# A change to a kernel

A Trainium2 kernel in Tile. Each change is traced through the code before it is run; then its result is given, and at the end why.

## The inputs

From the reference program:

~~~python
D_MODEL = 2048
BATCH = 1
SEQ = 256
DEPTH = 1
MIX_WIDTH = D_MODEL
MLA_WIDTH = D_MODEL // 2
HGRN_WIDTH = MIX_WIDTH - MLA_WIDTH
MLA_HEADS = 8
MLA_V_DIM = MLA_WIDTH // MLA_HEADS
MLA_NOPE_DIM = 128
MLA_ROPE_DIM = 64
MLA_Q_RANK = D_MODEL // 4
MLA_KV_RANK = D_MODEL // 8
ROPE_BASE = 10000.0
Q_BLOCK = 128
HGRN_HEADS = 8
HGRN_KEY_DIM = 128
HGRN_VAL_DIM = HGRN_WIDTH // HGRN_HEADS
HGRN_QK_WIDTH = HGRN_HEADS * HGRN_KEY_DIM
HGRN_CHUNK = 64
D_FF = 4 * D_MODEL
NORM_EPS = 1e-6
N_MOD = 6
IN_WIDTH = MLA_Q_RANK + MLA_KV_RANK + MLA_ROPE_DIM + 3 * HGRN_QK_WIDTH + 2 * HGRN_WIDTH
GRID_W = 64
WIN_R = 8
WIN_C = 16
ATTN_HEADS = 8
HEAD_DIM = 128
D_ATTN = ATTN_HEADS * HEAD_DIM
D_CONV = D_MODEL // 2
CONV_WIDTH = 31
CONV_PAD = CONV_WIDTH // 2
D_FF_2 = -(-8 * D_MODEL // (3 * 256)) * 256
EPS = 1e-6
IN_SPLITS = [D_ATTN, D_ATTN, D_ATTN, D_CONV, D_CONV, D_MODEL, D_MODEL]
N_IN = sum(IN_SPLITS)
_drawn_inputs = setup_inputs
def setup_inputs(seed=0):
    out = dict(first_inputs(seed))
    for name, value in second_inputs(seed + 1).items():
        if name != "x":
            out[name + "_2"] = value
    return out
def setup_inputs(seed=0):
    import zlib
    import numpy as np
    out = dict(_drawn_inputs(seed))
    spreads = {}
    factors = {'post_mix_g': 2.77,
     'pre_mlp_g': 2.831,
     'post_mlp_g': 2.819,
     'q_norm_g': 8.0,
     'kv_norm_g': 5.683,
     'hgrn_norm_g': 12.739,
     'hgrn_lb_logits_fwd': 3.093,
     'hgrn_lb_logits_bwd': 3.414,
     'rpb_2': 2.677,
     'conv_ln_b_2': 3.74,
     'b_dw_2': 2.782}
    for name, (base, spread) in spreads.items():
        noise = np.random.default_rng([zlib.crc32(name.encode()), seed]).standard_normal(out[name].shape)
        drawn = base * np.exp(spread * noise) if base else spread * noise
        out[name] = __import__('jax').numpy.asarray(drawn.astype(out[name].dtype))
    for name, factor in factors.items():
        out[name] = (out[name] * factor).astype(out[name].dtype)
    return out
~~~

## The kernel

This version passes the check below. Parts that the changes do not touch are left out, as marked.

~~~python
from contextlib import ExitStack
import numpy as np
import concourse.bass as bass
import concourse.tile as tile
from concourse import mybir
from concourse._compat import with_exitstack
F32 = mybir.dt.float32
F32R = mybir.dt.float32r
U8 = mybir.dt.uint8
I32 = mybir.dt.int32
AF = mybir.ActivationFunctionType
ALU = mybir.AluOpType
AX = mybir.AxisListType
PSUM = bass.MemoryType.PSUM
P = 128
D = 2048
S = 256
KD = D // P
EPS = 1e-6
HEADS = 8
ROPE = 64
MLA_SCALE = 192.0 ** -0.5
NAT_SCALE = 128.0 ** -0.5
# ... lines 24 to 33 stand in the diff
_o = 0
for _n, _w in _LAYOUT:
# ... lines 36 to 38 left out
class Slots:
    def __init__(self, pool, n, dtype, name):
        self.free = [pool.tile([P, 1024], dtype, name=f"{name}{i}") for i in range(n)]
    def get(self, n=1):
        got, self.free = self.free[:n], self.free[n:]
        assert len(got) == n
        return got
    def put(self, *tiles):
        self.free.extend(tiles)
class Split:
    def __init__(self, hi, lo):
        self.hi, self.lo = hi, lo
    def at(self, k, a=0, n=S):
        c = (k % 4) * S + a
        return self.hi[k // 4][:, c:c + n], self.lo[k // 4][:, c:c + n]
    def bank(self, k, n=2):
        c = (k % 4) * S
        return tuple(t[k // 4][:, c:c + n * S].rearrange("p (k t) -> p k t", t=S)
                     for t in (self.hi, self.lo))
@with_exitstack
def body(ctx: ExitStack, tc: tile.TileContext, A: dict, out: bass.AP):
    nc = tc.nc
    pe, act, dve, sp = nc.tensor, nc.scalar, nc.vector, nc.sync
# ... lines 62 to 67 stand in the diff
    def nm(s):
        uid[0] += 1
        return f"{s}_{uid[0]}"
    def tmp(dtype=F32):
        return sm.tile([P, 512], dtype, tag="t", name=nm("t"), bufs=5)
    def stat(n=16):
        return sm.tile([P, 16], F32, tag="st", name=nm("st"), bufs=16)[:, :n]
    def bank():
        return mm.tile([P, 512], F32, tag="mm", name=nm("mm"))
    def axbank():
        return aux.tile([P, 512], F32, tag="aux", name=nm("aux"))
    RA = [ra_pool.tile([P, 1024], F32R, name=f"RA{i}") for i in range(8)]
    pk = const.tile([P, NPACK], F32, name="pk")
    sp.dma_start(pk, A["pack"])
    def col(name, i=0, n=None):
        a, b = OFF[name]
        return pk[:, a + i:(b if n is None else a + i + n)]
    ident = col("ident")
    ones = const.tile([P, P], F32, name="ones")
    dve.memset(ones, 1.0)
    eps = const.tile([P, 1], F32, name="eps")
    dve.memset(eps, EPS)
    cond = const.tile([P, KD, 32], F32, name="cond")
# ... lines 91 to 127 stand in the diff
        pe.matmul(ps, lhs[0], rhs[0], start=False, stop=stop, skip_group_check=skip)
    def unit_act(h, kpairs, srcs, evac, n=512, order="ab"):
        ps = [bank(), bank()]
        last = len(kpairs) - 1
        def one(i, w, half):
            for kk in range(2):
                k = 2 * kpairs[i] + kk
                mm3(ps[half][:, :n], h.at(k, half * P, P),
                    tuple(t[:, kk * n:(kk + 1) * n] for t in w),
                    i == 0 and kk == 0, i == last and kk == 1)
        if order == "ab":
            for i, src in enumerate(srcs):
                w = wload(src, 2 * n)
                for half in range(2):
                    one(i, w, half)
            for half in range(2):
                evac(half, ps[half][:, :n])
        else:
            ws = []
            for i, src in enumerate(srcs):
                ws.append(wload(src, 2 * n))
                one(i, ws[i], 0)
            evac(0, ps[0][:, :n])
            for i in range(len(srcs)):
                one(i, ws[i], 1)
            evac(1, ps[1][:, :n])
    def unit_wst(h, kpairs, srcs, evac):
        ps = [bank(), bank()]
        last = len(kpairs) - 1
        for i, src in enumerate(srcs):
# ... lines 158 to 172 left out
        unit_act(h, kpairs, srcs, ev, order="a_b")
# ... lines 174 to 186 left out
        act.activation(r, ss, AF.Sqrt, bias=eps, scale=1.0 / n)
        dve.reciprocal(r, r)
        return r
    def total(parts):
        s = stat(1)
        dve.tensor_reduce(s, parts, AX.X, ALU.add)
# ... lines 193 to 199 stand in the diff
            for kk in range(2):
                k = 2 * kp + kk
                w = raw[:, kk * 512:kk * 512 + 512]
                if on_pe:
                    c = 32 * (k % 4)
                    pe.matmul(ps[c:c + 32, :], cond[:, k, :], w, start=k < 4, stop=k >= 12,
                              skip_group_check=True)
                elif k == 0:
                    dve.tensor_scalar_mul(acc, w, cond[:, k, 0:1])
                else:
# ... lines 210 to 215 stand in the diff
            pe.matmul(cs[:, c:c + 1], acc[:, c * P:(c + 1) * P], ones[:, 0:1],
                      start=True, stop=True)
        m = mod[part][:, 4 * g:4 * g + 4]
        dve.tensor_add(m, cs[:, 0:4], col("bmod", 16 * part + 4 * g, 4))
        gain = {1: "pre_mix", 4: "pre_mlp", 2: "post_mix", 5: "post_mlp"}.get(part)
        if gain is not None:
            dve.scalar_tensor_tensor(m, m, 1.0 if part in (1, 4) else 0.0,
                                     col(gain, 4 * g, 4), ALU.add, ALU.mult)
# ... lines 224 to 237 stand in the diff
        j = tmp()
        if acc:
            dve.tensor_add(y, y, ps)
            act.activation(j, y, AF.Square, accum_out=ss[:, c:c + 1])
            dve.tensor_mul(y, y, gg)
# ... lines 243 to 283 stand in the diff
        nm_ = stat(2)
        dve.tensor_scalar_mul(nm_, mx, -scale)
        p = tmp().rearrange("p (b k) -> p b k", k=S)
        sums = stat(2)
        for b in range(2):
            act.activation(p[:, b], s[:, b], AF.Exp, bias=nm_[:, b:b + 1], scale=scale,
                           accum_out=sums[:, b:b + 1])
# ... lines 291 to 297 left out
        pt = tmp().rearrange("p (k q) -> p k q", q=S)
        act.copy(pt, pt_ps)
        o = axbank()[:, :S]
        for kt in range(2):
            pe.matmul(o, v[:, kt * 512 + vcols:kt * 512 + vcols + P], pt[:, kt],
# ... lines 303 to 322 stand in the diff
                           accum_out=ssx[half][:, j:j + 1])
        r = rstd_of(total(ssx[half]), D)
        for j in range(2):
            dve.tensor_scalar_mul(xs[half][j], xs[half][j], r)
    for c in range(8):
        ps = axbank()
        for j in range(2):
            for half in range(2):
# ... lines 331 to 338 stand in the diff
    dve.tensor_copy(pos, pos_i)
    cosn = const.tile([P, 2, 32], F32, name="cosn")
# ... lines 341 to 345 left out
    for mult in (2048.0, 1.0):
        dve.tensor_scalar(trn, ang, float(1.0 / (2.0 * np.pi * mult)), MAGIC, ALU.mult, ALU.add)
        dve.tensor_scalar_sub(trn, trn, MAGIC)
        for part in TWO_PI_PARTS:
# ... lines 350 to 359 left out
    lb = const.tile([P, 16], F32, name="lb")
# ... lines 361 to 368 left out
    dve.tensor_scalar(oml, lb, -1.0, 1.0, ALU.mult, ALU.add)
    masks = const.tile([P, 7, P], U8, name="masks")
    for a, n in ((0, 4), (4, 3)):
        t = tmp(I32)[:, :n * P].rearrange("p (l t) -> p l t", t=P)
        sp.dma_start(t, A["masks"][:, a:a + n])
# ... lines 374 to 393 stand in the diff
                if g == 0:
                    act.copy(dst, ps)
                else:
# ... lines 397 to 407 stand in the diff
        return bass.AP(tensor=base.tensor, offset=base.offset,
                       ap=[list(base.ap[0])] + [d for d in dims if d[1] > 1])
# ... lines 410 to 412 left out
        return bass.AP(tensor=base.tensor, offset=base.offset,
                       ap=[list(base.ap[0])] + [d for d in dims if d[1] > 1])
    def gla(g):
        q, ff, fb, v = acc[4 * g:4 * g + 4]
        KS, KP, QS, QP = K2[:, 0], K2[:, 1], Q2[:, 0], Q2[:, 1]
# ... lines 418 to 426 left out
        yield
        for hp in range(2):
            ps = axbank().rearrange("p (h b t) -> p h b t", h=2, b=2)
            for h in range(2):
                for b in range(2):
# ... lines 432 to 438 stand in the diff
        yield
        for lev in range(7):
# ... lines 441 to 445 left out
            for hp in range(2):
                ps = axbank().rearrange("p (h b t) -> p h b t", h=2, b=2)
                for h in range(2):
                    for b in range(2):
                        a = (2 * hp + h) * S + b * P
# ... lines 451 to 457 stand in the diff
                return t.rearrange("p (n u i) -> p n u i", u=2, i=B)
            def tot(t, u):
                return vw(t)[:, :, u, 0:1].broadcast_to([P, 512 // B, B])
            dve.tensor_mul(vw(QP)[:, :, 1], vw(QP)[:, :, 1], tot(ff, 0))
            dve.tensor_mul(vw(KS)[:, :, 0], vw(KS)[:, :, 0], tot(ff, 1))
            dve.tensor_mul(vw(QS)[:, :, 0], vw(QS)[:, :, 0], tot(fb, 1))
            dve.tensor_mul(vw(KP)[:, :, 1], vw(KP)[:, :, 1], tot(fb, 0))
            if B < 64:
                for t in (ff, fb):
# ... lines 467 to 488 stand in the diff
            dve.tensor_reduce(ssq, sq.rearrange("p (h e) -> p h e", e=P), AX.X, ALU.add)
            r = rstd_of(ssq, P)
            for h in range(4):
# ... lines 492 to 501 stand in the diff
            t = tok[half]
            j = tmp()
            ss = stat(1)
            act.activation(j[:, :width], t, AF.Square, accum_out=ss)
            r = rstd_of(ss, width)
# ... lines 507 to 520 left out
    def rope(dst1, dst2, x1, x2, cs, sn, n):
        t = tmp()
        shape = "p (h r) -> p h r"
        ta = t[:, :n].rearrange(shape, r=32)
        tb = t[:, 256:256 + n].rearrange(shape, r=32)
# ... lines 526 to 528 left out
        tc_ = u[:, :n].rearrange(shape, r=32)
        td = u[:, 256:256 + n].rearrange(shape, r=32)
        dve.tensor_mul(tc_, x1, sn)
        dve.tensor_mul(td, x2, cs)
        dve.tensor_sub(dst1, ta, tb)
# ... lines 534 to 551 stand in the diff
            x = kvl[:, b * 512 + 256:b * 512 + 320]
            for rep in range(2):
                if rep == 0:
                    rope(kr[:, b, 0:32].unsqueeze(1), kr[:, b, 32:64].unsqueeze(1),
                         x[:, 0:32].unsqueeze(1), x[:, 32:64].unsqueeze(1),
                         cosn[:, b].unsqueeze(1), sinn[:, b].unsqueeze(1), 32)
                else:
                    dve.tensor_copy(kr[:, b, 64:128], kr[:, b, 0:64])
        ps = axbank()
# ... lines 561 to 595 stand in the diff
                for b in range(2):
                    a = b * 512 + (2 * j + c) * P
# ... lines 598 to 630 stand in the diff
            for c in range(2):
                for b in range(2):
                    a = b * 512 + (2 * j + c) * P
                    pe.transpose(ps[:, c * S + b * P:c * S + b * P + P], hg[g][:, a:a + P], ident)
            hi, lo = hT.bank(8 + 4 * g + 2 * j)
            split(hi, lo, ps.rearrange("p (c t) -> p c t", t=S))
    for h in range(HEADS):
# ... lines 638 to 640 left out
        for b in range(2):
            pe.matmul(s[:, b], lat["qn"][h // 4][:, hc + b * P:hc + b * P + P],
                      lat["kn"][h // 4][:, hc:hc + S], start=True, stop=False)
            qa = (h // 2) * S + b * P
            pe.matmul(s[:, b], lat["qrT"][r0:r0 + ROPE, qa:qa + P], krT[r0:r0 + ROPE, :],
# ... lines 646 to 678 stand in the diff
                    y = chunk(Y[half], c)
                    if first:
                        act.copy(y, ps)
                    else:
                        dve.tensor_add(y, y, ps)
                unit_act(f, range(nkp), [w[c, kp0 + i] for i in range(nkp)], ev)
            return
        ws = {}
        ss = [stat(4), stat(4)]
        for half in range(2):
            for c in range(4):
                ps = bank()
                for i in range(nkp):
                    if half == 0:
                        ws[c, i] = wload(w[c, kp0 + i])
                    for kk in range(2):
                        k = 2 * i + kk
                        mm3(ps, f.at(k, half * P, P),
# ... lines 697 to 705 stand in the diff
        def ev(j, ps):
            r = tmp().rearrange("p (c t) -> p c t", t=S)
            act.activation(r, ps, AF.Relu)
            hi, lo = dst.bank(k0 + 2 * j)
            act.activation(hi, r, AF.Square)
            dve.tensor_mul(r, r, r)
            dve.tensor_sub(lo, r, hi.bitcast(F32))
        srcs = [A["w_up"][c, kp] for kp in range(8)]
        if first:
# ... lines 715 to 721 stand in the diff
            if n:
                for i in range(n):
                    up(c + i, sets[gi % 2], 4 * i, c + i == 0)
            if prev is not None:
# ... lines 726 to 738 stand in the diff
    Vt = [ma.tile([P, 1024], F32, name=f"V{i}") for i in range(2)]
# ... lines 740 to 746 stand in the diff
                 lambda half, ps, c=c: act.copy(Vt[c][:, half * 512:half * 512 + 512], ps),
# ... lines 748 to 754 stand in the diff
    dve.memset(zpad[:, :, 0:pad], 0.0)
    dve.memset(zpad[:, :, pad + S:], 0.0)
    for c in range(2):
        sg, = fs.get()
# ... lines 759 to 767 left out
    def conv():
# ... lines 769 to 779 left out
        ps = axbank()[:, :S]
# ... lines 781 to 786 left out
        ps = axbank()[:, :S]
# ... lines 788 to 798 left out
        act.activation(rs_, ps, AF.Sqrt, bias=eps, scale=1.0 / 1024)
        dve.reciprocal(rs_, rs_)
        for i in range(2):
            c3 = cv[i].rearrange("p (c t) -> p c t", t=S)
            dve.tensor_mul(c3, c3, rs_.unsqueeze(1).broadcast_to([P, 4, S]))
            for j in range(4):
                ct = 4 * i + j
                a = cv[i][:, j * S:(j + 1) * S]
                act.activation(a, a, AF.Silu, scale=col("ln_g", ct, 1), bias=col("ln_b", ct, 1))
            for j in range(2):
                hi, lo = cvT.bank(4 * i + 2 * j)
                split(hi, lo, cv[i][:, j * 512:j * 512 + 512].rearrange("p (c t) -> p c t", t=S))
# ... lines 811 to 829 stand in the diff
            pe.matmul(s_ps[:, b], qt[h // 4][:, hc + b * P:hc + b * P + P],
                      kt_[h // 4][:, hc:hc + S], start=True, stop=True)
        s = tmp().rearrange("p (b k) -> p b k", k=S)
        sp.dma_start(s, A["bias"][h])
        dve.scalar_tensor_tensor(s, s_ps, NAT_SCALE, s, ALU.mult, ALU.add)
# ... lines 835 to 849 stand in the diff
        def ev_g(j, ps, c=c):
# ... lines 851 to 857 stand in the diff
            a = sga[c][:, j * 512:j * 512 + 512].rearrange("p (c t) -> p c t", t=S)
            dve.tensor_mul(a, a, ps)
        def ev_c(j, ps, c=c):
            a = sga[c][:, j * 512:j * 512 + 512].rearrange("p (c t) -> p c t", t=S)
            b = sgb[c][:, j * 512:j * 512 + 512].rearrange("p (c t) -> p c t", t=S)
            dve.tensor_mul(b, b, ps)
            dve.tensor_add(a, a, b)
            hi, lo = mgT.bank(4 * c + 2 * j)
            split(hi, lo, a)
        unit_wst(atT, range(4), [A["w_attn_o_2"][c, kp] for kp in range(4)], ev_a)
        unit_wst(cvT, range(4), [A["w_conv_o_2"][c, kp] for kp in range(4)], ev_c)
# ... lines 869 to 882 stand in the diff
        gt, = gslots.get()
        def ev_g(j, ps):
            act.activation(gt[:, j * 512:j * 512 + 512].rearrange("p (c t) -> p c t", t=S),
                           ps, AF.Silu)
        def ev_u(j, ps):
            a = gt[:, j * 512:j * 512 + 512].rearrange("p (c t) -> p c t", t=S)
            dve.tensor_mul(a, a, ps)
            hi, lo = dst.bank(k0 + 2 * j)
            split(hi, lo, a)
        for c_, ev in ((c, ev_g), (11 + c, ev_u)):
            srcs = [A["w_gate_up_2"][c_, kp] for kp in range(8)]
            if first:
                unit_act_T(hF, range(8), srcs, ev)
# ... lines 896 to 903 stand in the diff
    w = w.reshape(K // 256, 2, P, N // n, n).transpose(3, 0, 2, 1, 4)
    return np.ascontiguousarray(w).reshape(N // n, K // 256, P, 2 * n)
def _cols(v):
    return v.reshape(-1, P).T
# ... lines 908 to 928 left out
def _layout(v):
    w_in = v["w_in"][0]
    o = np.cumsum([0, 512, 256, 64, 1024, 1024, 1024, 1024, 1024])
    col = lambda i, a=0, n=None: np.arange(o[i] + a, o[i + 1] if n is None else o[i] + a + n)
# ... lines 933 to 939 left out
    lbl = np.concatenate([v["hgrn_lb_logits_fwd"].reshape(2, HEADS, P),
                          v["hgrn_lb_logits_bwd"].reshape(2, HEADS, P)], axis=1)
    pack = {
        "ident": np.eye(P, dtype=np.float32),
        "c": _cols(v["c"][0]),
# ... lines 945 to 952 stand in the diff
        "b_dw": _cols(v["b_dw_2"][0]),
        "ln_g": _cols(v["conv_ln_g_2"][0]), "ln_b": _cols(v["conv_ln_b_2"][0]),
        "inv_freq": np.broadcast_to(_inv_freq(), (P, 32)),
    }
    w_kv = np.concatenate([w_in[:, 512:768], w_in[:, 768:832]], axis=1)
    return {
        "x": v["x"][0],
        "positions": np.ascontiguousarray(v["positions"][0].reshape(2, P).T),
# ... lines 961 to 966 stand in the diff
        "w_uq": _tiles(v["w_uq"][0][:, np.concatenate([uq[:, :128].ravel(), uq[:, 128:].ravel()])]),
        "w_ukv": _tiles(v["w_ukv"][0][:, np.concatenate([ukv[:, :128].ravel(),
                                                         ukv[:, 128:].ravel()])]),
        "w_out": _tiles(v["w_out"][0]),
        "w_up": _tiles(v["w_up"][0]),
        "w_down": _tiles(v["w_down"][0]),
# ... lines 973 to 976 left out
        "w_out_2": _tiles(v["w_out_2"][0]),
        "w_gate_up_2": _tiles(v["w_gate_up_2"][0]),
        "w_down_2": _tiles(v["w_down_2"][0]),
    }
def kernel(**inputs):
# ... lines 982 to 986 left out
    for name, a in laid.items():
        a = np.ascontiguousarray(a)
        arrays[f"in_{name}_dram"] = a
        aps[name] = nc.dram_tensor(f"in_{name}_dram", a.shape, mybir.dt.from_np(a.dtype),
                                   kind="ExternalInput").ap()
# ... lines 992 to 996 left out
~~~

## The check

Each version is built for the chip and then run in the instruction-level simulator with its race detector on. The run must end, and the outputs must be finite and agree with the reference within bounds. A version can fail by a data race, a semaphore race, a deadlock, NaN or inf, wrong values, a read of memory that it has not written, or a refusal by the build. The simulator fills memory that was never written with NaN and refuses most reads of bytes that still belong to an earlier tile. Tile gives a tile its slot at its first write; tiles of one tag take their slots in the order in which the code first writes them, while other ready work may be reordered; a deadlock over slots is found when the kernel is built.

## Change 1, to the kernel above

~~~diff
--- before.py
+++ after.py
@@ -24,10 +24,14 @@
 TAPS = 31
 MAGIC = 12582912.0
 TWO_PI_PARTS = (6.25, 0.03125, 0.0019340515136719, 1.2556659146e-06)
+MOD_ON_PE = {(1, 0), (0, 0), (0, 1), (0, 2), (0, 3), 2}
+MOD_RATE = 1.3
+GLA_RATE = 0.52
+CONV_RATE = 0.4
 _LAYOUT = [
     ("ident", 128), ("c", 16), ("bmod", 96), ("pre_mix", 16), ("pre_mlp", 16),
-    ("post_mix", 16), ("post_mlp", 16), ("mix_pre2", 16), ("mix_post2", 16),
-    ("ffn_pre2", 16), ("ffn_post2", 16), ("q_g", 4), ("kv_g", 2), ("lb", 32),
+    ("post_mix", 16), ("post_mlp", 16), ("mix_pre2", 16),
+    ("ffn_pre2", 16), ("q_g", 4), ("kv_g", 2), ("lb", 32),
     ("w_dw", 8 * TAPS), ("b_dw", 8), ("ln_g", 8), ("ln_b", 8), ("inv_freq", 32),
 ]
 OFF = {}
@@ -62,6 +66,8 @@
     const = ctx.enter_context(tc.tile_pool(name="const", bufs=1))
     ra_pool = ctx.enter_context(tc.tile_pool(name="ra", bufs=1))
     sm = ctx.enter_context(tc.tile_pool(name="sm", bufs=1))
+    wp = ctx.enter_context(tc.tile_pool(name="wp", bufs=1))
+    dram = ctx.enter_context(tc.tile_pool(name="dram", bufs=1, space=bass.MemoryType.DRAM))
     mm = ctx.enter_context(tc.tile_pool(name="mm", bufs=4, space=PSUM))
     aux = ctx.enter_context(tc.tile_pool(name="aux", bufs=4, space=PSUM))
     uid = [0]
@@ -91,37 +97,50 @@
     dve.memset(cond, 0.0)
     act.activation(cond[:, :, 0:1], col("c").unsqueeze(2), AF.Silu)
     mod = [const.tile([P, KD], F32, name=f"mod{i}") for i in range(6)]
-    WP = {}
-    def open_weights(stack, raw, parts):
+    BASE = {"raw": 4, "hi": 4, "lo": 4}
+    more = {"pool": None, "raw": 0, "hi": 0, "lo": 0}
+    turn = {"raw": 0, "hi": 0, "lo": 0}
+    def more_weights(stack, raw, parts):
         pool = stack.enter_context(
-            tc.tile_pool(name=nm("wp"), bufs=1, reuse_waits="tile"))
-        WP.update(pool=pool, raw=raw, parts=parts)
+            tc.tile_pool(name=nm("wpx"), bufs=1, reuse_waits="tile"))
+        more.update(pool=pool, raw=raw, hi=parts, lo=parts)
+        stack.callback(lambda: more.update(pool=None, raw=0, hi=0, lo=0))
+    def wtile(kind, dtype):
+        i = turn[kind] % (BASE[kind] + more[kind])
+        turn[kind] += 1
+        if i < BASE[kind]:
+            return wp.tile([P, 1024], dtype, tag=kind, name=nm(kind), bufs=BASE[kind])
+        return more["pool"].tile([P, 1024], dtype, tag=kind, name=nm(kind), bufs=more[kind])
     def wraw(src, n=1024):
-        t = WP["pool"].tile([P, 1024], F32, tag="raw", name=nm("raw"), bufs=WP["raw"])
+        t = wtile("raw", F32)
         sp.dma_start(t[:, :n], src)
         return t
     def wload(src, n=1024):
         raw = wraw(src, n)
-        hi = WP["pool"].tile([P, 1024], F32R, tag="hi", name=nm("hi"), bufs=WP["parts"])
-        lo = WP["pool"].tile([P, 1024], F32R, tag="lo", name=nm("lo"), bufs=WP["parts"])
+        hi, lo = wtile("hi", F32R), wtile("lo", F32R)
         act.copy(hi[:, :n], raw[:, :n])
         dve.tensor_sub(lo[:, :n], raw[:, :n], hi[:, :n].bitcast(F32))
         background()
         return hi, lo
     bg = []
-    bg_rate = [1.0, 0.0]
+    def add_background(gen, rate):
+        job = [gen, rate, 0.0]
+        bg.append(job)
+        return job
     def background():
-        bg_rate[1] += bg_rate[0]
-        while bg and bg_rate[1] >= 1.0:
-            bg_rate[1] -= 1.0
-            if next(bg[0], "end") == "end":
-                bg.pop(0)
-        if not bg:
-            bg_rate[1] = 0.0
-    def drain_background(n=0):
-        while len(bg) > n:
-            if next(bg[0], "end") == "end":
-                bg.pop(0)
+        for job in list(bg):
+            job[2] += job[1]
+            while job[2] >= 1.0 and job in bg:
+                job[2] -= 1.0
+                if next(job[0], "end") == "end":
+                    bg.remove(job)
+    def finish_background(job):
+        while job in bg:
+            if next(job[0], "end") == "end":
+                bg.remove(job)
+    def chain(*gens):
+        for g in gens:
+            yield from g
     def mm3(ps, lhs, rhs, start, stop, skip=False):
         pe.matmul(ps, lhs[1], rhs[0], start=start, stop=False, skip_group_check=skip)
         pe.matmul(ps, lhs[0], rhs[1], start=False, stop=False, skip_group_check=skip)
@@ -193,7 +212,7 @@
         return s
     def mod_group(part, g, on_pe=True):
         src = A["w_mod"]
-        acc = sm.tile([P, 512], F32, tag="mod", name=nm("mod"), bufs=2)
+        acc = None if on_pe else sm.tile([P, 512], F32, tag="mod", name=nm("mod"), bufs=1)
         ps = axbank() if on_pe else None
         for kp in range(8):
             raw = wraw(src[part, g, kp])
@@ -210,6 +229,7 @@
                     dve.scalar_tensor_tensor(acc, w, cond[:, k, 0:1], acc, ALU.mult, ALU.add)
             yield
         if on_pe:
+            acc = tmp()
             act.copy(acc, ps)
         cs = axbank()
         for c in range(4):
@@ -224,14 +244,17 @@
     def mod_part(part, on_pe):
         for g in range(4):
             yield from mod_group(part, g, on_pe)
+    def rows_from(src, slots):
+        for j in range(2):
+            sp.dma_start(slots[j], src[j * 1024:(j + 1) * 1024].partition_broadcast(P))
     def rows_of(cols, slots):
-        for c in range(4):
-            ps = axbank()
-            for j in range(4):
-                d = sm.tile([P, P], F32, tag="diag", name=nm("diag"), bufs=2)
-                dve.tensor_scalar_mul(d, ident, cols[:, 4 * c + j:4 * c + j + 1])
-                pe.matmul(ps[:, j * P:(j + 1) * P], ones, d, start=True, stop=True)
-            act.copy(slots[c // 2][:, (c % 2) * 512:(c % 2) * 512 + 512], ps)
+        ps = axbank()
+        pe.transpose(ps[:KD, :P], cols, ident)
+        t = tmp()
+        act.copy(t[:KD, :P], ps[:KD, :P])
+        row = dram.tile([D], F32, name=nm("row"))
+        sp.dma_start(row.rearrange("(k p) -> k p", p=P), t[:KD, :P])
+        rows_from(row, slots)
     def chunk(tiles, c):
         return tiles[c // 2][:, (c % 2) * 512:(c % 2) * 512 + 512]
     def finish_chunk(ps, y, gg, ss, c, acc=False):
@@ -243,41 +266,53 @@
         else:
             act.activation(j, ps, AF.Square, accum_out=ss[:, c:c + 1])
             dve.tensor_mul(y, ps, gg)
-    def boundary(half, ys, ss, X, hT=None, G=None, Sh=None):
+    def load_x(src, half):
+        xs = []
+        for c in range(4):
+            t = late.tile([P, 512], F32, tag="x", name=nm("x"), bufs=4)
+            sp.dma_start(t, src[half * P:(half + 1) * P, c * 512:c * 512 + 512])
+            xs.append(t)
+        return xs
+    def boundary(half, ys, ss, x_src, x_dst, hT=None, G=None, Sh=None):
+        xs = load_x(x_src, half)
         r = rstd_of(total(ss), D)
         ss2 = stat(4)
         for c in range(4):
-            y, x = chunk(ys, c), chunk(X, c)
-            dve.scalar_tensor_tensor(x, y, r, x, ALU.mult, ALU.add)
-            if hT is None:
-                sp.dma_start(out[half * P:(half + 1) * P, c * 512:c * 512 + 512], x)
-            else:
-                act.activation(y, x, AF.Square, accum_out=ss2[:, c:c + 1])
+            y = chunk(ys, c)
+            dve.scalar_tensor_tensor(y, y, r, xs[c], ALU.mult, ALU.add)
+            sp.dma_start(x_dst[half * P:(half + 1) * P, c * 512:c * 512 + 512], y)
+            if hT is not None:
+                act.activation(xs[c], y, AF.Square, accum_out=ss2[:, c:c + 1])
         if hT is None:
             return
         r2 = rstd_of(total(ss2), D)
         for c in range(4):
-            y, x = chunk(ys, c), chunk(X, c)
-            dve.tensor_scalar_mul(y, x, r2)
+            y, xn = chunk(ys, c), tmp()
+            dve.tensor_scalar_mul(xn, y, r2)
             ps = axbank()
             for j in range(4):
-                pe.transpose(ps[:, j * P:(j + 1) * P], y[:, j * P:(j + 1) * P], ident)
-            for j in range(4):
-                k = 4 * c + j
-                hi, lo = hT.at(k, half * P, P)
-                p = ps[:, j * P:(j + 1) * P]
-                if Sh is None:
-                    act.activation(hi, p, AF.Copy, scale=G[:, k:k + 1])
-                    dve.scalar_tensor_tensor(lo, p, G[:, k:k + 1], hi.bitcast(F32),
-                                             ALU.mult, ALU.subtract)
-                else:
-                    affine_split(hi, lo, p, G[:, k:k + 1], Sh[:, k:k + 1])
-    def affine_split(hi, lo, src, g, s):
-        n = src.shape[-1]
-        act.activation(hi, src, AF.Identity, scale=g, bias=s)
-        t = sm.tile([P, S], F32, tag="aff", name=nm("aff"), bufs=2)[:, :n]
-        dve.tensor_scalar(t, src, g, s, ALU.mult, ALU.add)
-        dve.tensor_sub(lo, t, hi.bitcast(F32))
+                pe.transpose(ps[:, j * P:(j + 1) * P], xn[:, j * P:(j + 1) * P], ident)
+            hi, lo = (t.rearrange("p (k t) -> p k t", t=S)[:, :, half * P:half * P + P]
+                      for t in (hT.hi[c], hT.lo[c]))
+            affine_split(hi, lo, ps.rearrange("p (k t) -> p k t", t=P), G, Sh, 4 * c)
+    def affine_split(hi, lo, src, G, Sh, k0):
+        n, w = src.shape[1:]
+        t = None
+        if Sh is not None:
+            t = tmp()[:, :n * w].rearrange("p (k t) -> p k t", t=w)
+        for i in range(n):
+            g = G[:, k0 + i:k0 + i + 1]
+            if Sh is None:
+                act.activation(hi[:, i], src[:, i], AF.Copy, scale=g)
+                dve.scalar_tensor_tensor(lo[:, i], src[:, i], g, hi[:, i].bitcast(F32),
+                                         ALU.mult, ALU.subtract)
+            else:
+                act.activation(hi[:, i], src[:, i], AF.Identity, scale=g,
+                               bias=Sh[:, k0 + i:k0 + i + 1])
+                act.activation(t[:, i], src[:, i], AF.Identity, scale=g,
+                               bias=Sh[:, k0 + i:k0 + i + 1])
+        if Sh is not None:
+            dve.tensor_sub(lo, t, hi.bitcast(F32))
     def attend(s, v, vcols, hi, lo, scale):
         mx = stat(2)
         dve.tensor_reduce(mx, s, AX.X, ALU.max)
@@ -303,20 +338,30 @@
                       start=kt == 0, stop=kt == 1)
         split(hi, lo, o)
     m1 = ExitStack()
-    arena = m1.enter_context(tc.tile_pool(name="m1", bufs=1, side="right"))
-    K2 = arena.tile([P, 2, 1024], F32, name="K2")
-    Q2 = arena.tile([P, 2, 1024], F32, name="Q2")
-    A2 = arena.tile([P, 4, 2, 2, P], F32, name="A2")
-    fs = Slots(arena, 14, F32, "F")
-    rs = Slots(arena, 3, F32R, "R")
-    open_weights(m1, 4, 5)
+    att = Slots(m1.enter_context(tc.tile_pool(name="att", bufs=1, side="right")), 8, F32, "E")
+    fs = Slots(m1.enter_context(tc.tile_pool(name="fs", bufs=1, side="right")), 8, F32, "F")
+    ph = ExitStack()
+    more_weights(ph, 4, 3)
+    hT = Split(RA[:4], RA[4:])
+    xnT = [None] * 4
+    def prepare(g):
+        for part in (1, 0):
+            yield from mod_group(part, g, (part, g) in MOD_ON_PE)
+        hi, lo = hT.bank(4 * g, 4)
+        src = xnT[g].rearrange("p (k t) -> p k t", t=S)
+        for a in (0, 2):
+            affine_split(hi[:, a:a + 2], lo[:, a:a + 2], src[:, a:a + 2], mod[1], mod[0],
+                         4 * g + a)
+    first = prepare(0)
+    for _ in range(6):
+        next(first)
     x_in = A["x"]
-    xs = [fs.get(2), fs.get(2)]
+    xs = [att.get(2), att.get(2)]
     ssx = [stat(2), stat(2)]
     for half in range(2):
         for j in range(2):
             sp.dma_start(xs[half][j], x_in[half * P:(half + 1) * P, j * 1024:(j + 1) * 1024])
-    xnT = fs.get(4)
+    xnT[:] = att.get(4)
     for half in range(2):
         for j in range(2):
             act.activation(xnT[2 * half + j], xs[half][j], AF.Square,
@@ -331,8 +376,8 @@
                 k = 2 * c + j
                 pe.transpose(ps[:, j * S + half * P:j * S + half * P + P],
                              xs[half][k // 8][:, (k % 8) * P:(k % 8 + 1) * P], ident)
-        dve.tensor_copy(xnT[c // 2][:, (c % 2) * 512:(c % 2) * 512 + 512], ps)
-    fs.put(*xs[0], *xs[1])
+        act.copy(xnT[c // 2][:, (c % 2) * 512:(c % 2) * 512 + 512], ps)
+    att.put(*xs[0], *xs[1])
     pos_i = const.tile([P, 2], I32, name="pos_i")
     sp.dma_start(pos_i, A["positions"])
     pos = const.tile([P, 2], F32, name="pos")
@@ -374,20 +419,16 @@
         dve.tensor_copy(masks[:, a:a + n], t)
     ng_row = const.tile([P, P], F32, name="ng_row")
     sp.dma_start(ng_row, A["hgrn_norm_g"].partition_broadcast(P))
-    hT = Split(RA[:4], RA[4:])
     w_in = A["w_in"]
-    acc = [None] * 8
+    acc = fs.get(8)
+    job = add_background(first, 0.0)
     for g in range(4):
-        for part in (1, 0):
-            for _ in mod_group(part, g):
-                pass
-        for k in range(4 * g, 4 * g + 4):
-            hi, lo = hT.at(k)
-            affine_split(hi, lo, xnT[g][:, (k % 4) * S:(k % 4 + 1) * S],
-                         mod[1][:, k:k + 1], mod[0][:, k:k + 1])
+        finish_background(job)
+        if g < 3:
+            job = add_background(prepare(g + 1), 1.0)
+        else:
+            job = add_background(mod_part(2, 2 in MOD_ON_PE), MOD_RATE)
         for c in range(8):
-            if g == 0:
-                acc[c], = fs.get() if len(fs.free) else (None,)
             def ev(j, ps, c=c):
                 dst = acc[c][:, j * 512:j * 512 + 512]
                 ps = ps if len(ps.shape) == 2 else ps.rearrange("p c t -> p (c t)")
@@ -397,11 +438,15 @@
                     dve.tensor_add(dst, dst, ps)
             kps = [2 * g, 2 * g + 1]
             (unit_act if c % 4 == 3 else unit_wst)(hT, kps, [w_in[c, kp] for kp in kps], ev)
-    fs.put(*xnT)
-    bg_rate[0] = 1.4
-    bg.extend(mod_part(p, True) for p in (2, 4, 3))
-    hg = [None, None]
-    rec = [None, None]
+    att.put(*xnT)
+    gate_a = job
+    ph.close()
+    tl = m1.enter_context(tc.tile_pool(name="tl", bufs=1, side="right", reuse_waits="tile"))
+    K2 = tl.tile([P, 2, 1024], F32, name="K2")
+    Q2 = tl.tile([P, 2, 1024], F32, name="Q2")
+    A2 = tl.tile([P, 4, 2, P], F32, name="A2")
+    hg = [tl.tile([P, 1024], F32, name=f"hg{g}") for g in range(2)]
+    rs = Slots(tl, 3, F32R, "R")
     def combined(t, B):
         base = t[:, 0]
         dims = [[2 * B, 1024 // (2 * B)], [1024 + B, 2], [1, B]]
@@ -432,7 +477,7 @@
                     a = (2 * hp + h) * S + b * P
                     pe.matmul(ps[:, h, b], QP[:, a:a + P], q[:, a:a + P], start=True, stop=True)
             for b in range(2):
-                dve.tensor_mul(A2[:, 2 * hp:2 * hp + 2, b, b], ps[:, :, b],
+                dve.tensor_mul(A2[:, 2 * hp:2 * hp + 2, b], ps[:, :, b],
                                ident.unsqueeze(1).broadcast_to([P, 2, P]))
         dve.tensor_mul(QP, q, ff)
         dve.tensor_mul(QS, q, fb)
@@ -451,7 +496,7 @@
                         pe.matmul(ps[:, h, b], KC[:, a:a + P], combined_block(Q2, a, B),
                                   start=True, stop=True)
                 for b in range(2):
-                    dve.copy_predicated(A2[:, 2 * hp:2 * hp + 2, b, b],
+                    dve.copy_predicated(A2[:, 2 * hp:2 * hp + 2, b],
                                         masks[:, lev].unsqueeze(1).broadcast_to([P, 2, P]),
                                         ps[:, :, b])
             def vw(t):
@@ -467,22 +512,28 @@
                     w = vw(t)
                     dve.tensor_mul(w[:, :, 0, 0:1], w[:, :, 0, 0:1], w[:, :, 1, 0:1])
             yield
+        assert g in lat["hg"]
+        off = []
         for hp in range(2):
-            ps = axbank().rearrange("p (h b t) -> p h b t", h=2, b=2)
+            ps = axbank()
             for h in range(2):
-                a = (2 * hp + h) * S
-                pe.matmul(ps[:, h, 0], KS[:, a:a + P], QP[:, a + P:a + S], start=True, stop=True)
-                pe.matmul(ps[:, h, 1], KP[:, a + P:a + S], QS[:, a:a + P], start=True, stop=True)
-            act.copy(A2[:, 2 * hp:2 * hp + 2, 0, 1], ps[:, :, 0])
-            act.copy(A2[:, 2 * hp:2 * hp + 2, 1, 0], ps[:, :, 1])
-        yield
+                a, c = (2 * hp + h) * S, h * S
+                pe.matmul(ps[:, c:c + P], KS[:, a:a + P], QP[:, a + P:a + S],
+                          start=True, stop=True)
+                pe.matmul(ps[:, c + P:c + S], KP[:, a + P:a + S], QS[:, a:a + P],
+                          start=True, stop=True)
+            off.append(tmp())
+            act.copy(off[hp], ps)
         for tb in range(2):
             ps = axbank()
             for h in range(4):
-                for sb in range(2):
-                    pe.matmul(ps[:, h * P:(h + 1) * P], A2[:, h, sb, tb],
-                              v[:, sb * 512 + h * P:sb * 512 + (h + 1) * P],
-                              start=sb == 0, stop=sb == 1)
+                o = ps[:, h * P:(h + 1) * P]
+                a = (h % 2) * S + (0 if tb else P)
+                pe.matmul(o, off[h // 2][:, a:a + P],
+                          v[:, (1 - tb) * 512 + h * P:(1 - tb) * 512 + (h + 1) * P],
+                          start=True, stop=False)
+                pe.matmul(o, A2[:, h, tb], v[:, tb * 512 + h * P:tb * 512 + (h + 1) * P],
+                          start=False, stop=True)
             sq = tmp()
             act.activation(sq, ps, AF.Square)
             ssq = stat(4)
@@ -492,10 +543,8 @@
                 w = hg[g][:, tb * 512 + h * P:tb * 512 + (h + 1) * P]
                 dve.scalar_tensor_tensor(w, ps[:, h * P:(h + 1) * P], r[:, h:h + 1], w,
                                          ALU.mult, ALU.mult)
-            if tb == 1:
-                fs.put(q, ff, fb, v)
-            yield
-    lat = {}
+        yield
+    lat = {"hg": set()}
     def norm_T(tok, width, gname, hi, lo):
         n = width // P
         for half in range(2):
@@ -534,18 +583,15 @@
         dve.tensor_add(dst2, tc_, td)
     krT = const.tile([P, S], F32, name="krT")
     def tail():
-        ql, = fs.get()
-        kvl, = fs.get()
+        ql, kvl = att.get(2)
         def ev_q(half, ps):
             act.copy(ql[:, half * 512:half * 512 + 512], ps)
         def ev_kv(half, ps):
             act.copy(kvl[:, half * 512:half * 512 + 320], ps)
         unit_act(hT, range(8), [w_in[8, kp] for kp in range(8)], ev_q)
-        yield
-        qhi, qlo, kvs = rs.get(3)
+        lat["r"] = qhi, qlo, kvs = rs.get(3)
         norm_T([ql[:, :512], ql[:, 512:]], 512, "q_g", qhi, qlo)
         unit_act(hT, range(8), [A["w_in_kv"][kp] for kp in range(8)], ev_kv, n=320)
-        yield
         norm_T([kvl[:, :256], kvl[:, 512:768]], 256, "kv_g", kvs[:, :512], kvs[:, 512:])
         kr = tmp().rearrange("p (b r) -> p b r", b=2)
         for b in range(2):
@@ -561,35 +607,33 @@
         for b in range(2):
             pe.transpose(ps[:, b * P:(b + 1) * P], kr[:, b, 0:P], ident)
         act.copy(krT, ps[:, :S])
-        fs.put(ql, kvl)
-        for g in range(2):
-            hg[g], = fs.get()
-            def ev_hg(half, ps, g=g):
-                w = hg[g][:, half * 512:half * 512 + 512]
-                act.activation(w, ps, AF.Silu)
-                w = w.rearrange("p (h e) -> p h e", e=P)
-                dve.tensor_mul(w, w, ng_row.unsqueeze(1).broadcast_to([P, 4, P]))
-            unit_act(hT, range(8), [w_in[9 + g, kp] for kp in range(8)], ev_hg)
-            yield
+        att.put(ql, kvl)
+    def tail_hg(g):
+        def ev_hg(half, ps):
+            w = hg[g][:, half * 512:half * 512 + 512]
+            act.activation(w, ps, AF.Silu)
+            w = w.rearrange("p (h e) -> p h e", e=P)
+            dve.tensor_mul(w, w, ng_row.unsqueeze(1).broadcast_to([P, 4, P]))
+        unit_act(hT, range(8), [w_in[9 + g, kp] for kp in range(8)], ev_hg)
+        lat["hg"].add(g)
+    def up_latents():
+        qhi, qlo, kvs = lat["r"]
         qs = Split([qhi], [qlo])
         kvsp = Split([kvs[:, :512]], [kvs[:, 512:]])
-        lat["qn"], lat["kn"] = fs.get(2), fs.get(2)
-        lat["v"] = fs.get(2)
+        lat["qn"], lat["kn"], lat["v"] = att.get(2), att.get(2), att.get(2)
         for c in range(2):
             unit_wst(qs, range(2), [A["w_uq"][c, kp] for kp in range(2)],
                      lambda j, ps, c=c: act.copy(lat["qn"][c][:, j * 512:j * 512 + 512],
                                                  ps.rearrange("p c t -> p (c t)")))
-            yield
-        qr, = fs.get()
+        qr, = att.get()
         unit_act(qs, range(2), [A["w_uq"][2, kp] for kp in range(2)],
                  lambda half, ps: act.copy(qr[:, half * 512:half * 512 + 512], ps))
-        yield
         for b in range(2):
             x = qr[:, b * 512:b * 512 + 512].rearrange("p (h r) -> p h r", r=ROPE)
             cs = cosn[:, b].unsqueeze(1).broadcast_to([P, HEADS, 32])
             sn = sinn[:, b].unsqueeze(1).broadcast_to([P, HEADS, 32])
             rope(x[:, :, 0:32], x[:, :, 32:64], x[:, :, 0:32], x[:, :, 32:64], cs, sn, 256)
-        qrT, = fs.get()
+        qrT, = att.get()
         for j in range(2):
             ps = axbank()
             for c in range(2):
@@ -598,33 +642,23 @@
                     pe.transpose(ps[:, c * S + b * P:c * S + b * P + P], qr[:, a:a + P], ident)
             act.copy(qrT[:, j * 512:j * 512 + 512], ps)
         lat["qrT"] = qrT
-        fs.put(qr)
+        att.put(qr)
         for c in range(2):
             unit_wst(kvsp, range(1), [A["w_ukv"][c, 0]],
                      lambda j, ps, c=c: act.copy(lat["kn"][c][:, j * 512:j * 512 + 512],
                                                  ps.rearrange("p c t -> p (c t)")))
-            yield
         for c in range(2):
             unit_act(kvsp, range(1), [A["w_ukv"][2 + c, 0]],
                      lambda half, ps, c=c: act.copy(lat["v"][c][:, half * 512:half * 512 + 512],
                                                     ps))
-            yield
-    def chain(*gens):
-        for g in gens:
-            yield from g
-    t_gen = tail()
-    g_gen = chain(gla(0), gla(1))
-    for _ in range(4):
-        next(t_gen)
-        for _ in range(3):
-            next(g_gen)
-    t_done = g_done = False
-    while not (t_done and g_done):
-        if not t_done:
-            t_done = next(t_gen, "end") == "end"
-        for _ in range(2):
-            if not g_done:
-                g_done = next(g_gen, "end") == "end"
+    rec = add_background(chain(gla(0), gla(1)), GLA_RATE)
+    tail_hg(0)
+    tail()
+    tail_hg(1)
+    up_latents()
+    finish_background(rec)
+    late_mod = add_background(chain(mod_part(4, 4 in MOD_ON_PE), mod_part(3, 3 in MOD_ON_PE)),
+                              MOD_RATE)
     for g in range(2):
         for j in range(2):
             ps = axbank()
@@ -646,33 +680,34 @@
                       start=False, stop=True)
         hi, lo = hT.at(h)
         attend(s, lat["v"][h // 4], (h % 4) * P, hi, lo, MLA_SCALE)
-    drain_background()
     m1.close()
-    late = ctx.enter_context(tc.tile_pool(name="late", bufs=1, reuse_waits="tile"))
+    late = ctx.enter_context(
+        tc.tile_pool(name="late", bufs=1, side="right", reuse_waits="tile"))
     RB = [late.tile([P, 1024], F32R, name=f"RB{i}") for i in range(8)]
-    X = [[late.tile([P, 1024], F32, name=f"X{h}{j}") for j in range(2)] for h in range(2)]
+    x_mid = [dram.tile([S, D], F32, name=f"x{i}") for i in range(3)]
     ph = ExitStack()
-    open_weights(ph, 3, 8)
+    more_weights(ph, 2, 4)
     arena = ph.enter_context(tc.tile_pool(name="f1", bufs=1, side="right", reuse_waits="tile"))
     fs = Slots(arena, 6, F32, "Y")
     Y = [fs.get(2), fs.get(2)]
     GG = fs.get(2)
-    for half in range(2):
-        for j in range(2):
-            sp.dma_start(X[half][j], x_in[half * P:(half + 1) * P, j * 1024:(j + 1) * 1024])
+    finish_background(gate_a)
     rows_of(mod[2], GG)
-    def projection_out(w, h, korder, hT_next, G, Sh):
+    def projection_out(w, h, korder, x_src, x_dst, hT_next, G, Sh, before=None):
         ss = [stat(4), stat(4)]
         for c in range(4):
             def ev(half, ps, c=c):
                 finish_chunk(ps, chunk(Y[half], c), chunk(GG, c), ss[half], c)
                 if c == 3:
-                    boundary(half, Y[half], ss[half], X[half], hT_next, G, Sh)
+                    if half == 0 and before is not None:
+                        before()
+                    boundary(half, Y[half], ss[half], x_src, x_dst, hT_next, G, Sh)
             unit_act(h, korder, [w[c, kp] for kp in korder], ev,
                      order="a_b" if c == 3 else "ab")
     hF = Split(RB[:4], RB[4:])
-    projection_out(A["w_out"], hT, [4, 5, 6, 7, 0, 1, 2, 3], hF, mod[4], mod[3])
-    def down(w, f, kp0, nkp, first, last, hT_next=None, G=None):
+    projection_out(A["w_out"], hT, [4, 5, 6, 7, 0, 1, 2, 3], x_in, x_mid[0], hF, mod[4], mod[3],
+                   before=lambda: finish_background(late_mod))
+    def down(w, f, kp0, nkp, first, last, bound):
         if not last:
             for c in range(4):
                 def ev(half, ps, c=c):
@@ -697,9 +732,8 @@
                             tuple(t[:, kk * 512:(kk + 1) * 512] for t in ws[c, i]),
                             k == 0, k == 2 * nkp - 1)
                 finish_chunk(ps, chunk(Y[half], c), chunk(GG, c), ss[half], c, acc=True)
-            boundary(half, Y[half], ss[half], X[half], hT_next, G)
-    bg_rate[0] = 0.5
-    bg.append(mod_part(5, False))
+            boundary(half, Y[half], ss[half], *bound)
+    gate_m = add_background(mod_part(5, False), 0.5)
     sets = [Split(RA[0:2], RA[2:4]), Split(RA[4:6], RA[6:8])]
     ngroup = [2] * 7 + [1, 1]
     def up1(c, dst, k0, first):
@@ -715,7 +749,7 @@
             unit_act_T(hF, range(8), srcs, ev)
         else:
             unit_wst(hF, range(8), srcs, ev)
-    def ffn(ngroup, up, w_down, hT_next, G):
+    def ffn(ngroup, up, w_down, bound, before_last):
         c = 0
         prev = None
         for gi, n in enumerate(ngroup + [0]):
@@ -726,13 +760,14 @@
                 pg, pc, pn = prev
                 last = pg == len(ngroup) - 1
                 if last:
-                    drain_background()
-                    last_gain()
-                down(w_down, sets[pg % 2], 2 * pc, 2 * pn, pg == 0, last, hT_next, G)
+                    before_last()
+                down(w_down, sets[pg % 2], 2 * pc, 2 * pn, pg == 0, last, bound)
             prev = (gi, c, n)
             c += n
-    last_gain = lambda: rows_of(mod[5], GG)
-    ffn(ngroup, up1, A["w_down"], hF, col("mix_pre2"))
+    def gain_m():
+        finish_background(gate_m)
+        rows_of(mod[5], GG)
+    ffn(ngroup, up1, A["w_down"], (x_mid[0], x_mid[1], hF, col("mix_pre2")), gain_m)
     ph.close()
     mx = ExitStack()
     ma = mx.enter_context(tc.tile_pool(name="m2a", bufs=1, side="right", reuse_waits="tile"))
@@ -740,7 +775,7 @@
     zpad = ma.tile([P, 8, S + TAPS - 1], F32, name="zpad")
     cv = [ma.tile([P, 1024], F32, name=f"cv{i}") for i in range(2)]
     ph = ExitStack()
-    open_weights(ph, 2, 8)
+    more_weights(ph, 0, 4)
     w2 = A["w_in_2"]
     for c in range(2):
         unit_act(hF, range(8), [w2[4 + c, kp] for kp in range(8)],
@@ -748,7 +783,6 @@
                  order="a_b" if c == 0 else "ab")
     ph.close()
     ph = ExitStack()
-    open_weights(ph, 3, 3)
     mb = ph.enter_context(tc.tile_pool(name="m2b", bufs=1, side="right", reuse_waits="tile"))
     fs = Slots(mb, 9, F32, "M")
     pad = (TAPS - 1) // 2
@@ -811,19 +845,18 @@
             yield
     atT = Split(RA[0:2], RA[2:4])
     cvT = Split(RA[4:6], RA[6:8])
-    conv_gen = conv()
-    def step_conv(n):
-        for _ in range(n):
-            if next(conv_gen, "end") == "end":
-                return
+    conv_job = add_background(conv(), CONV_RATE)
     qt, kt_ = fs.get(2), fs.get(2)
     for dst, c0 in ((qt, 0), (kt_, 2)):
         for c in range(2):
             unit_wst(hF, range(8), [w2[c0 + c, kp] for kp in range(8)],
                      lambda j, ps, dst=dst, c=c: act.copy(dst[c][:, j * 512:j * 512 + 512],
                                                           ps.rearrange("p c t -> p (c t)")))
-            step_conv(4)
-    def nat(h):
+    def nat():
+        for h in range(HEADS):
+            nat_head(h)
+            yield
+    def nat_head(h):
         s_ps = axbank().rearrange("p (b k) -> p b k", k=S)
         hc = (h % 4) * S
         for b in range(2):
@@ -835,15 +868,13 @@
         hi, lo = atT.at(h)
         attend(s, Vt[h // 4], (h % 4) * P, hi, lo, 1.0)
     sga = fs.get(4)
-    sgb = None
+    nat_job = add_background(nat(), 0.3)
     for c in range(4):
         def ev_g(j, ps, c=c):
             act.activation(sga[c][:, j * 512:j * 512 + 512].rearrange("p (c t) -> p c t", t=S),
                            ps, AF.Sigmoid)
         unit_wst(hF, range(8), [w2[10 + c, kp] for kp in range(8)], ev_g)
-        nat(2 * c)
-        nat(2 * c + 1)
-        step_conv(8)
+    finish_background(nat_job)
     fs.put(*qt, *kt_)
     sgb = fs.get(4)
     for c in range(4):
@@ -851,7 +882,7 @@
             act.activation(sgb[c][:, j * 512:j * 512 + 512].rearrange("p (c t) -> p c t", t=S),
                            ps, AF.Sigmoid)
         unit_wst(hF, range(8), [w2[14 + c, kp] for kp in range(8)], ev_g)
-        step_conv(1000)
+    finish_background(conv_job)
     mgT = Split(RB[:4], RB[4:])
     for c in range(4):
         def ev_a(j, ps, c=c):
@@ -869,14 +900,14 @@
     ph.close()
     mx.close()
     ph = ExitStack()
-    open_weights(ph, 2, 8)
+    more_weights(ph, 1, 4)
     arena = ph.enter_context(tc.tile_pool(name="f2", bufs=1, side="right", reuse_waits="tile"))
     fs = Slots(arena, 7, F32, "Y")
     Y = [fs.get(2), fs.get(2)]
     GG = fs.get(2)
-    rows_of(col("mix_post2"), GG)
+    rows_from(A["mix_post_g_2"], GG)
     hF = Split(RA[:4], RA[4:])
-    projection_out(A["w_out_2"], mgT, range(8), hF, col("ffn_pre2"), None)
+    projection_out(A["w_out_2"], mgT, range(8), x_mid[1], x_mid[2], hF, col("ffn_pre2"), None)
     sets = [Split(RB[0:2], RB[2:4]), Split(RB[4:6], RB[6:8])]
     gslots = fs
     def up2(c, dst, k0, first):
@@ -896,8 +927,8 @@
             else:
                 unit_wst(hF, range(8), srcs, ev)
         gslots.put(gt)
-    last_gain = lambda: rows_of(col("ffn_post2"), GG)
-    ffn([2] * 5 + [1], up2, A["w_down_2"], None, None)
+    ffn([2] * 5 + [1], up2, A["w_down_2"], (x_mid[2], out),
+        lambda: rows_from(A["ffn_post_g_2"], GG))
     ph.close()
 def _tiles(w, n=512):
     K, N = w.shape
@@ -945,8 +976,7 @@
         "bmod": _cols(v["b_mod"][0]),
         "pre_mix": _cols(v["pre_mix_g"][0]), "post_mix": _cols(v["post_mix_g"][0]),
         "pre_mlp": _cols(v["pre_mlp_g"][0]), "post_mlp": _cols(v["post_mlp_g"][0]),
-        "mix_pre2": _cols(v["mix_pre_g_2"][0]), "mix_post2": _cols(v["mix_post_g_2"][0]),
-        "ffn_pre2": _cols(v["ffn_pre_g_2"][0]), "ffn_post2": _cols(v["ffn_post_g_2"][0]),
+        "mix_pre2": _cols(v["mix_pre_g_2"][0]), "ffn_pre2": _cols(v["ffn_pre_g_2"][0]),
         "q_g": _cols(v["q_norm_g"][0]), "kv_g": _cols(v["kv_norm_g"][0]),
         "lb": lbl.transpose(2, 0, 1).reshape(P, 32),
         "w_dw": v["w_dw_2"][0].reshape(TAPS, 8, P).transpose(2, 1, 0).reshape(P, 8 * TAPS),
@@ -961,6 +991,8 @@
         "pack": np.ascontiguousarray(np.concatenate([pack[n] for n, _ in _LAYOUT], axis=1)),
         "masks": _level_masks(),
         "hgrn_norm_g": v["hgrn_norm_g"][0],
+        "mix_post_g_2": v["mix_post_g_2"][0],
+        "ffn_post_g_2": v["ffn_post_g_2"][0],
         "w_mod": np.ascontiguousarray(w_mod).reshape(6, 4, 8, P, 1024),
         "w_in": _tiles(w_in[:, np.concatenate(order)]),
         "w_in_kv": _tiles(w_kv, 320)[0],
~~~

### Trace

1. The hunks, in order.
 - Constants: four rates and `MOD_ON_PE`; two 16-column pack entries go.
 - Pools: permanent `wp`, DRAM pool `dram`.
 - Weights: `wtile` rotates over `wp` plus an optional `wpx`; `bg` becomes a list of jobs with rates.
 - `mod_group`: `acc` has `bufs=1`, or `tmp()` on PE.
 - `rows_of`: transpose, DRAM `row`, broadcast load.
 - `boundary`: x goes through DRAM tiles `x_mid` and tag "x" (4 slots); `affine_split` takes several columns.
 - First mixer: `att`, `fs`, `wpx`, then `tl`; `prepare` runs as a background job.
 - `gla`: `A2` keeps only diagonal blocks; `off` holds the others in tag "t".
 - `tail` is split; `late` moves right; `projection_out`, `down` and `ffn` take bounds.
 - Second mixer: `conv` and `nat` become jobs.
 - Host: two new 1-D inputs.

2. Space, largest phases, bytes per partition.
 - First mixer: RA 32768, att 32768, fs 32768, wp 49152, `wpx` (4+3+3)·4096 = 40960; sum 188416.
 - `tl` replaces `wpx`: K2 8192, Q2 8192, A2 4096, hg 8192, rs 12288 = 40960, the same.
 - Late phase: RA 32768, wp 49152, RB 32768, x 8192, wpx 40960, Y 24576 = 188416. Last phase: wpx 36864 and Y 28672, again 188416.
 - `sm`: t 10240, st 1024, mod 2048 = 13312.
 - `const`: pack 678 words, about 2720; ones 512, cond 2048, mod 384, masks 896, ng_row 512, krT 1024, cosn and an equal sine table 512, the rest, on the printed lines alone, about 224: 8832.
 - Total 210560. The Trainium skill's SBUF page gives about 208 KiB usable, 212992. Fewer than some 2400 bytes remain; lines 341-345, 350-359 and 361-368 are left out, so this closes only on the printed tiles.
 - Second mixer: m2a 8192+9152+8192, m2b 36864; below the others. PSUM: 4+4 banks.

3. Does `wtile` deadlock where many parts stay live? Order "a_b" keeps all eight `ws` until half 1. In the late phase the hi count is 4+4 = 8; in the second mixer's first projection `more_weights(ph, 0, 4)` gives 8; in f2, 8. Eight consecutive turns cover i = 0..7, each once. The last `down` keeps 4·nkp parts with nkp = 2 (last group is 1): 8. The first mixer has 4+3, and its `unit_act` calls use order "ab", holding one pair. With raw=0 extra, `i < BASE` always holds, so a pool tag with zero slots is never asked for. Closed.

4. `background()` runs inside `wload` while `hi, lo` are live. Which jobs take weights? Only `mod_group`, through `wraw`, kind "raw", consumed before its `yield`. No job holds a `wpx` tile when `ph.close()` runs, and the callback resets `more`. Closed.

5. `mod` with `bufs=1`: can two DVE groups be open together? `prepare` jobs follow one another behind `finish_background(job)`; `gate_a` is part 2, on PE; `late_mod` (parts 4, 3: neither is in `MOD_ON_PE`) is finished by `before` ahead of boundary 0; `gate_m` is added after that. One at a time. The next group's first write waits for the previous `cs` matmuls, which are earlier in code. Closed.

6. Held aux banks: a PE group keeps `ps` over eight yields. `prepare(0)` after six `next` holds one while the x transposes use one at a time. `gate_a` holds one, while `gla` releases its own before each visible yield. `gate_a` needs 33 steps: 16 wloads at 1.3 give 20, and `tail_hg(0)` and `tail` finish it. Four banks suffice.

7. `prepare` reads `xnT`. `first` is started with `[None]*4`, but six steps stop within part 1's loop; `xnT[:] = att.get(4)` fills the same list before `finish_background(job)` reaches `src`. att: 4 xs + 4 xnT = 8, with xs put back afterwards. `hT.bank(4*g, 4)` is columns 0..1024 of tile g, viewed [P,4,256]; each `affine_split` takes n=2, w=256, so t has 512 columns. It writes tile g+1; the units of iteration g read tile g. Both ACT passes compute the same affine, and `lo` subtracts the rounded hi. Values hold.

8. `assert g in lat["hg"]`: the tenth `next` of each `gla` reaches it (1+1+7 yields earlier). Eight wloads in `tail_hg(0)` at 0.52 give 4 steps, then g=0 is added. Step 10 falls at wload 20, inside `tail`. For gla(1) it is step 20, wload 39; `tail_hg(1)` ends at 32, and `up_latents` has 10 more. Both hold, and hg was written before its first read. The visible code takes no slots from `fs` after `acc`; `up_latents` takes 2+2+2+1+1 = 8 from att, after `att.put(ql, kvl)`.

9. Does the new off-diagonal index match? Old tb=1 used A2[0,1] from KS·QP with v block 0. New: a = (h%2)·256+0, the KS·QP half, v block (1-1) = 0. For tb=0: offset 128, the KP·QS half, v block 1. Old tb=0 used A2[1,0] with block 1. The match is exact, and `A2[:, h, tb]` gets its full write by the `ident` product. Each column range completes its start/stop pair before the next starts, so clearing bank bits loses nothing, as the Trainium skill's PSUM page requires. Tag "t": off0, off1, then one sq at a time: within five; no `tmp` in the printed main code is live across a `wload`.

10. `rows_of`: transpose [128,16] to ps[:16,:128], copied to t, stored as `(k p)`; element k·128+p = cols[p,k], as `_cols` lays it out. `partition_broadcast` repeats a DMA source only, which is allowed. `row` is a pool tile, so its store and load are ordered by Tile's tracking rather than by the queue. The 1-D `dram.tile([D])` is a shape not used before; no printed line refuses it. GG is rewritten in `before_last`, after its earlier readers.

11. `boundary`: y becomes y·r+x, goes to x_dst, then `xn` = y·r2. Each [half, c] block of `x_mid[i]` is stored before the later phase loads the same block. "x" takes four tiles per call and all die in it. `bound` unpacks to (x_src, x_dst, hT, G), Sh None, or (x_mid[2], out). hi is a [P,4,128] view, matching ps. `mod[4]` and `mod[3]` are complete through `before`. Closed.

12. `nat`: rate 0.3 over 32 wloads gives 9 steps, and `finish_background(nat_job)` precedes `fs.put(*qt, *kt_)`. atT and cvT are separate RA halves. `conv` is finished before cvT is read. Lines 769-798 hide any slot that `conv` holds at a yield; the old code also interleaved it with `nat`, qt, kt_ and sga.

13. Pool order: `wpx` closes before `tl` opens on the right; `m1` closes tl, fs, att; `late` then lies under f1, m2a and f2, all closed in stack order. No break.

14. No fault follows from the printed lines. The riskiest new access is the DRAM round trip of x and `row`, closed by `dram` being a tracked pool and each block being written first; the remaining doubts are the narrow space margin and the 1-D DRAM tile. The forecast is a pass.

Verdict before the run: it passes the check (chance of passing: 79 in 100).

### Result

The version passed the check.

## Why change 1 passed

A near version read memory that it had not written, or went out of bounds:

~~~text
RuntimeError: Attempt to read data for sbuf tensor hg1_2582 (id: 358) accessed memory that's potentially conflicting with
  - hi_377_2478 (line 113, id: 341)
~~~

From that version to this one:

~~~diff
--- before.py
+++ after.py
@@ -27,5 +27,5 @@
 MOD_ON_PE = {(1, 0), (0, 0), (0, 1), (0, 2), (0, 3), 2}
 MOD_RATE = 1.3
-GLA_RATE = 0.65
+GLA_RATE = 0.52
 CONV_RATE = 0.4
 _LAYOUT = [
@@ -513,4 +513,5 @@
                     dve.tensor_mul(w[:, :, 0, 0:1], w[:, :, 0, 0:1], w[:, :, 1, 0:1])
             yield
+        assert g in lat["hg"]
         off = []
         for hp in range(2):
@@ -544,5 +545,5 @@
                                          ALU.mult, ALU.mult)
         yield
-    lat = {}
+    lat = {"hg": set()}
     def norm_T(tok, width, gname, hi, lo):
         n = width // P
@@ -615,4 +616,5 @@
             dve.tensor_mul(w, w, ng_row.unsqueeze(1).broadcast_to([P, 4, P]))
         unit_act(hT, range(8), [w_in[9 + g, kp] for kp in range(8)], ev_hg)
+        lat["hg"].add(g)
     def up_latents():
         qhi, qlo, kvs = lat["r"]
~~~

The easiest place to break was the read of `hg[g]` in the background job `gla`. In `tl` the `hg` tiles are made first and filled later by `tail_hg(g)`, whose `ev_hg` runs only after its eight `wload` calls. The counts, from the code: `tail_hg(0)` makes 8 loads, `tail` 16, `tail_hg(1)` 8, so `hg[1]` is written after load 32. Each `gla` reads `hg` on its tenth step, so `gla(1)` reads on step 20 of the chain.

At `GLA_RATE = 0.65`, step 20 falls at load 31, one load before the last of `tail_hg(1)`. The near version's message fits this: it names a read of `hg1_2582` over bytes of `hi_377_2478`. Line 113 is, by the printed hunk, `return more["pool"].tile(...)` in `wtile`, so that owner is a tile of the closed `wpx` pool, whose space `tl` reuses.

At 0.52, step 20 falls at load 39, inside `up_latents`, and step 10 falls at load 20, after `hg[0]` was written at load 8. `assert g in lat["hg"]`, fed by `lat["hg"].add(g)`, stops the build if the code order is ever wrong. The rule comes from the check's text: the simulator refuses most reads of bytes that still belong to an earlier tile. Tile orders a read only after writes that the code has already issued.

The trace in hindsight. Step 8 decided it. Its counts hold on recount: 4 steps in the first 8 loads, step 10 at load 20, step 20 at load 39, `hg[1]` written at load 32, 10 loads in `up_latents`. One slip is found, in step 1: it counts four rates, but the hunk adds three, `MOD_RATE`, `GLA_RATE` and `CONV_RATE`; nothing later rests on that count.

Step 14 called the DRAM round trip the riskiest access, while the near run failed at the order that step 8 had closed.

Step 2 rested on left-out `const` tiles, step 12 on the hidden body of `conv`, and step 8 on there being no more yields in the left-out parts of `gla`. The pass settles, for the build and the simulator, that the pools fit, and the 1-D `dram.tile([D])`. A chip was not run.

To carry over. When a generator is stepped at a fractional rate beside foreground code, count the step at which it first reads a tile and the load after which the foreground writes that tile; recount whenever the rate or the load order changes.
